# A change to a kernel

A Trainium2 kernel in Tile for eight cores. Each change is traced through the code before it is run; then its result is given, and at the end why.

## The inputs

From the reference program:

~~~python
D_MODEL = 1024
BATCH = 1
SEQ = 512
DEPTH = 2
GRID_W = 64
HEAD_DIM = 64
EPS = 1e-6
NA_HEADS = 6
NA_WIN_H = 8
NA_WIN_W = 16
A_WIDTH = NA_HEADS * HEAD_DIM
MLA_HEADS = 6
MLA_Q_RANK = 256
MLA_KV_RANK = 128
MLA_NOPE = 64
MLA_ROPE = 32
MLA_QK = MLA_NOPE + MLA_ROPE
MLA_V = 64
B_WIDTH = MLA_HEADS * MLA_V
ROPE_THETA = 10000.0
Q_BLOCK = 128
CONV_GROUPS = 4
CONV_CH = CONV_GROUPS * HEAD_DIM
CONV_W = 3
C_WIDTH = CONV_CH
D_MIX = A_WIDTH + B_WIDTH + C_WIDTH
IN_SIZES = (A_WIDTH, A_WIDTH, A_WIDTH, MLA_Q_RANK, MLA_KV_RANK, MLA_ROPE, C_WIDTH, C_WIDTH, C_WIDTH)
IN_COLS = sum(IN_SIZES)
N_EXPERTS = 16
EXPERT_FF = 1024
CAPACITY_FACTOR = 2
kernel_name = 'hybrid_natten_mla_shortconv_ec_moe'
_drawn_inputs = setup_float32
def setup_float32(seed: int = 0) -> dict:
    key = jax.random.key(0)
    ks = jax.random.split(key, 22)
    f32 = jnp.float32
    def nrm(k, shape, scale):
        return jax.random.normal(k, shape, f32) * scale
    def gain(k, shape):
        return 1.0 + 0.05 * jax.random.normal(k, shape, f32)
    res_scale = (2 * DEPTH) ** -0.5
    return {
        'x': nrm(ks[0], (BATCH, SEQ, D_MODEL), 1.0),
        'norm_mix': gain(ks[1], (DEPTH, D_MODEL)),
        'w_in': nrm(ks[2], (DEPTH, D_MODEL, IN_COLS), D_MODEL ** -0.5),
        'q_norm_a': gain(ks[3], (DEPTH, HEAD_DIM)),
        'k_norm_a': gain(ks[4], (DEPTH, HEAD_DIM)),
        'rpb': nrm(ks[5], (DEPTH, NA_HEADS, 2 * NA_WIN_H - 1, 2 * NA_WIN_W - 1), 0.1),
        'cq_norm': gain(ks[6], (DEPTH, MLA_Q_RANK)),
        'w_uq': nrm(ks[7], (DEPTH, MLA_Q_RANK, MLA_HEADS * MLA_QK), MLA_Q_RANK ** -0.5),
        'ckv_norm': gain(ks[8], (DEPTH, MLA_KV_RANK)),
        'w_ukv': nrm(ks[9], (DEPTH, MLA_KV_RANK, MLA_HEADS * (MLA_NOPE + MLA_V)), MLA_KV_RANK ** -0.5),
        'q_norm_b': gain(ks[10], (DEPTH, MLA_QK)),
        'k_norm_b': gain(ks[11], (DEPTH, MLA_QK)),
        'conv_w': nrm(ks[12], (DEPTH, CONV_W, CONV_CH), CONV_W ** -0.5),
        'out_norm': gain(ks[13], (DEPTH, D_MIX)),
        'w_out': nrm(ks[14], (DEPTH, D_MIX, D_MODEL), D_MIX ** -0.5 * res_scale),
        'norm_ffn': gain(ks[15], (DEPTH, D_MODEL)),
        'w_router': nrm(ks[16], (DEPTH, D_MODEL, N_EXPERTS), D_MODEL ** -0.5),
        'b_router': nrm(ks[17], (DEPTH, N_EXPERTS), 0.01),
        'w_gate': nrm(ks[18], (DEPTH, N_EXPERTS, D_MODEL, EXPERT_FF), D_MODEL ** -0.5),
        'w_up': nrm(ks[19], (DEPTH, N_EXPERTS, D_MODEL, EXPERT_FF), D_MODEL ** -0.5),
        'w_down': nrm(ks[20], (DEPTH, N_EXPERTS, EXPERT_FF, D_MODEL), EXPERT_FF ** -0.5),
    }
def setup_float32(seed=0):
    import zlib
    import numpy as np
    out = dict(_drawn_inputs(seed))
    spreads = {}
    factors = {'b_router': 22.387}
    for name, (base, spread) in spreads.items():
        noise = np.random.default_rng([zlib.crc32(name.encode()), seed]).standard_normal(out[name].shape)
        drawn = base * np.exp(spread * noise) if base else spread * noise
        out[name] = jnp.asarray(drawn.astype(out[name].dtype))
    for name, factor in factors.items():
        out[name] = (out[name] * factor).astype(out[name].dtype)
    return out
def setup_inputs():
    return {k: jnp.asarray(v).astype(jnp.bfloat16) for k, v in setup_float32(0).items()}
~~~

## The kernel

This version passes the check below. Parts that the changes do not touch are left out, as marked.

~~~python
import ml_dtypes
import numpy as np
import concourse.bass as bass
from concourse import mybir
F32 = mybir.dt.float32
BF = mybir.dt.bfloat16
ALU = mybir.AluOpType
AF = mybir.ActivationFunctionType
AX = mybir.AxisListType
ALL = ("core_a", "core_b", "hbm")
GROUPS = [list(range(8))]
NEG = -30000.0
EPS = 1e-6
NRING = 13
def input_shard_spec():
    s = (None, ALL, None, None)
    return {"w_gate": s, "w_up": s, "w_down": s, "conv_w": (None, None, ALL)}
def _consts():
    bfd = ml_dtypes.bfloat16
    p = np.arange(128)
    hi, lo = p // 64, p % 64
    ident = np.eye(128, dtype=np.float32)
    iota = np.broadcast_to(np.arange(64, dtype=np.float32), (128, 64))
    cl, r = lo // 8, lo % 8
    krsel = np.zeros((128, 64), np.float32)
    for i in range(32):
        krsel[i, i] = 1.0
        krsel[(i + 16) % 32, 32 + i] = 1.0
    cbf = np.concatenate([ident, iota, krsel], axis=1).astype(bfd)
    oneh = np.zeros((8, 248), np.float32)
    for rr in range(8):
        oneh[7 - rr, 120 + rr] = 1.0
    J = (lo[:, None] == lo[None, :]).astype(np.float32)
    M0 = J * (hi[:, None] == 0)
    M1 = J * (hi[:, None] == 1)
    BO = (hi[:, None] == hi[None, :]).astype(np.float32)
    I2 = (lo[:, None] == np.arange(64)[None, :]).astype(np.float32)
    R = np.arange(8)
    idx = (r[None, :64] * 64 + R[:, None] * 8 + cl[None, :64]).astype(np.float32)
    idxrow = np.broadcast_to(idx.reshape(1, 512), (128, 512))
    idxcol = idx[:, lo].T
    nn = np.where(hi == 0, 256.0, 128.0)[:, None]
    one = np.ones((128, 1))
    eps = np.concatenate([nn * EPS, np.sqrt(nn), one * EPS, one * 64 * EPS, one * 96 * EPS, one * 256 * EPS, one * 384 * EPS, one], axis=1)
    cf = np.concatenate([J, eps, BO, M0, M1, I2, np.ones((128, 128)), idxcol], axis=1).astype(np.float32)
    inv = 10000.0 ** (-np.arange(16, dtype=np.float32) / 16)
    T = np.arange(4)[None, :] * 128 + p[:, None]
    s = (T % 8) * 64 + T // 8
    ang = s[:, :, None].astype(np.float32) * inv[None, None, :]
    co, si = np.cos(ang), np.sin(ang)
    rot = np.concatenate([co, co, -si, si], axis=2).astype(np.float32)
    c = np.arange(4)[None, :] * 16 + p[:, None] // 8
    st = np.clip(c - 8, 0, 48)
    kc = np.arange(4)[:, None] * 16 - 8 + np.arange(32)[None, :]
    ok = (kc[None] >= st[:, :, None]) & (kc[None] < st[:, :, None] + 16)
    mask = np.repeat(np.where(ok, 0.0, NEG), 8, axis=2)
    return cbf, cf, oneh.astype(bfd), rot, mask.astype(bfd), idxrow.astype(np.float32).copy()
def bc(ap, n):
    return ap.unsqueeze(len(ap.shape)).to_broadcast(list(ap.shape) + [n])
def kernel(tc, ins, outs):
    nc = tc.nc
    V, A, G, T, SP = nc.vector, nc.scalar, nc.gpsimd, nc.tensor, nc.sync
    cbf_np, cf_np, oneh_np, rot_np, mask_np, idxrow_np = _consts()
    cbf_d = nc.inline_tensor(cbf_np, "cbf_c")
    cf_d = nc.inline_tensor(cf_np, "cf_c")
    oneh_d = nc.inline_tensor(oneh_np, "oneh_c")
    rot_d = nc.inline_tensor(rot_np, "rot_c")
    mask_d = nc.inline_tensor(mask_np, "mask_c")
    idxrow_d = nc.inline_tensor(idxrow_np, "idxrow_c")
    pid = nc.partition_id()
    hd = pid % 6
    cvD = [nc.dram_tensor(f"cvD{l}", [8, 32, 64], BF) for l in range(2)]
    def dap(name, off, dims):
        return bass.AP(ins[name], off, dims)
    def sync_dep(a, b):
        tc.add_manual_dep(a.ins, b.ins.name, mybir.DependencyInfo(mybir.DependencyClass.Sync, mybir.DependencyReason.DATA), reason="pace")
    with tc.sbuf_pool(name="sb", bufs=1) as sb, tc.sbuf_pool(name="wk", bufs=2) as wk, tc.sbuf_pool(name="f2p", bufs=4) as f2p, tc.sbuf_pool(name="rg", bufs=NRING) as rg, tc.psum_pool(name="pp", bufs=8) as pp:
        def ps(dt=F32):
            return pp.tile([128, 512 if dt == F32 else 1024], dt, name="ps", tag="ps")
        def f2(name):
            return f2p.tile([128, 512], F32, name=name, tag="f2")
        stream = []
        def wdma(out, in_):
            d = SP.dma_start(out=out, in_=in_)
            stream.append(d)
            if len(stream) > 3:
                sync_dep(d, stream[-4])
            return d
        ring = {}
# ... lines 90 to 95 left out
        def load_unit(u):
            w = rg.tile([128, 8, 512], BF, name="ring", tag="ring")
# ... lines 98 to 123 left out
            return ds
        def prefetch(n, gate=None):
            for _ in range(n):
                if nxt[0] < len(units):
                    ds = load_unit(units[nxt[0]])
                    if gate is not None:
                        for d in ds[:4]:
                            sync_dep(d, gate)
                        gate = None
                    nxt[0] += 1
        A.preload_act_table_set("natural_log_exp_and_others")
        xb = sb.tile([128, 512], BF, name="xb")
        xv = ins["x"][0].rearrange("(r n c) (h f) -> n h c r f", r=8, n=8, c=8, h=2)
        A.dma_start(out=xb[0:64, :], in_=xv[bass.ds(pid, 1), 0].squeeze(0))
        xd = SP.dma_start(out=xb[64:128, :], in_=xv[bass.ds(pid, 1), 1].squeeze(0))
        cf = sb.tile([128, cf_np.shape[1]], F32, name="cf")
        grow = sb.tile([128, 2, 2, 512], BF, name="grow")
        cbf = sb.tile([128, cbf_np.shape[1]], BF, name="cbf")
        A.dma_start(out=cf[:, 0:136], in_=cf_d[:, 0:136])
        for h in range(2):
            gd = A.dma_start(out=grow[h * 64:(h + 1) * 64, 0], in_=dap("norm_mix", h * 512, [[0, 64], [1024, 2], [1, 512]]))
        A.dma_start(out=cbf[:], in_=cbf_d[:, :])
        prefetch(1)
        prefetch(1, gd)
        prm = sb.tile([32, 128], BF, name="prm")
        G.memset(prm[:], 0.0)
        G.dma_start(out=prm[0:4, :], in_=ins["cq_norm"][:, :].rearrange("l (h p) -> (l h) p", p=128))
        G.dma_start(out=prm[4:6, :], in_=ins["ckv_norm"][:, :])
        wuq_b = sb.tile([128, 2, 2, 96], BF, name="wuq_b")
        for l in range(2):
            G.dma_start(out=wuq_b[:, l], in_=ins["w_uq"][l].rearrange("(k p) c -> p k c", p=128)[:, :, bass.ds(hd * 96, 96)])
        wukv = sb.tile([128, 2, 128], BF, name="wukv")
        G.dma_start(out=wukv[:], in_=ins["w_ukv"][:, :, bass.ds(hd * 128, 128)].rearrange("l p c -> p l c"))
        G.dma_start(out=prm[6:8, 0:64], in_=ins["q_norm_a"][:, :])
        G.dma_start(out=prm[8:10, 0:64], in_=ins["k_norm_a"][:, :])
        G.dma_start(out=prm[10:12, 0:96], in_=ins["q_norm_b"][:, :])
        G.dma_start(out=prm[12:14, 0:96], in_=ins["k_norm_b"][:, :])
        G.dma_start(out=prm[14:20, 0:32], in_=ins["conv_w"][:, :, :].rearrange("l t c -> (l t) c"))
        G.dma_start(out=prm[20:24, :], in_=dap("out_norm", 768, [[1024, 2], [128, 2], [1, 128]]))
        prg = sb.tile([12, 128], BF, name="prg")
# ... lines 164 to 166 left out
        SP.dma_start(out=cf[:, 136:], in_=cf_d[:, 136:])
        rot = f2("rot")
        SP.dma_start(out=rot[:, 0:256].rearrange("p (b c) -> p b c", b=4), in_=rot_d[:, :, :])
        ropg = sb.tile([128, 2, 2, 32], BF, name="ropg")
        for i, nm in enumerate(("q_norm_b", "k_norm_b")):
            SP.dma_start(out=ropg[:, i], in_=dap(nm, 64, [[0, 128], [96, 2], [1, 32]]))
        w16 = sb.tile([8, 2, 6, 248], BF, name="w16", tag="bigB")
        for l in range(2):
            SP.dma_start(out=w16[:, l], in_=dap("rpb", l * 2790, [[31, 8], [465, 6], [1, 248]]))
        oneh = sb.tile([8, 248], BF, name="oneh")
        SP.dma_start(out=oneh[:], in_=oneh_d[:, :])
        mask = sb.tile([128, 4, 256], BF, name="mask", tag="Sm")
        SP.dma_start(out=mask[:], in_=mask_d[:, :, :])
        brow = sb.tile([128, 2, 16], BF, name="brow")
        wr = sb.tile([128, 2, 8, 16], BF, name="wr")
        idxrow = f2("idxrow")
        def late_params(gate):
            d = SP.dma_start(out=brow[:], in_=dap("b_router", 0, [[0, 128], [16, 2], [1, 16]]))
            sync_dep(d, gate)
            for l in range(2):
                SP.dma_start(out=wr[:, l], in_=ins["w_router"][l].rearrange("(k p) e -> p k e", p=128))
            for h in range(2):
                SP.dma_start(out=grow[h * 64:(h + 1) * 64, 1], in_=dap("norm_ffn", h * 512, [[0, 64], [1024, 2], [1, 512]]))
            SP.dma_start(out=idxrow[:], in_=idxrow_d[:, :])
        J = cf[:, 0:128]
        neps, sqn, e1, e64, e96, e256, e384, ec1 = (cf[:, 128 + i:129 + i] for i in range(8))
        BO = cf[:, 136:264]
        M = [cf[:, 264:392], cf[:, 392:520]]
# ... lines 195 to 197 left out
        ident = cbf[:, 0:128]
        iota = cbf[:, 128:192]
        krsel = cbf[0:32, 192:256]
        x = sb.tile([128, 512], F32, name="x")
        V.tensor_copy(x[:], xb[:])
        def allgather(out_ap, in_ap, pat, key="repeat"):
            with tc.collective(replica_groups=GROUPS, shared_outs=[out_ap], sems=1) as cc:
                inc = cc.remote_dma_broadcast_einops(out_ap, in_ap, remote_sem=cc.sems[0], **{key: pat})
                cc.wait_inc(cc.sems[0], inc if isinstance(inc, int) else 16, acquire=[out_ap])
        def rsq(out, in_, bias, scale=1.0):
            A.activation(out, in_, AF.Ln, bias=bias, scale=scale)
            A.activation(out, out, AF.Exp, scale=-0.5)
        def norm(gi, l):
            junk = wk.tile([128, 512], BF, name="junk", tag="junk")
            ss = wk.tile([128, 1], F32, name="ss", tag="ss")
            A.activation(junk[:], x[:], AF.Square, scale=1.0 / 32.0, accum_out=ss[:])
            p = ps()
            T.matmul(p[:, 0:1], lhsT=J, rhs=ss[:], start=True, stop=True)
            r = wk.tile([128, 1], F32, name="r", tag="r")
            rsq(r[:], p[:, 0:1], e1)
            hn = sb.tile([128, 512], BF, name="hn", tag="hn")
            V.scalar_tensor_tensor(out=hn[:], in0=x[:], scalar=r[:], in1=grow[:, gi, l, :], op0=ALU.mult, op1=ALU.mult)
            pt = ps(BF)
            for c in range(4):
                T.transpose(pt[:, c * 128:(c + 1) * 128], hn[:, c * 128:(c + 1) * 128], ident)
            hT = sb.tile([128, 4, 128], BF, name="hT", tag="hT")
            V.tensor_copy(hT[:].rearrange("p c t -> p (c t)"), pt[:, 0:512])
            return hn, hT
        def softmax(S, n, lsum, j):
            nm = wk.tile([128, 1], F32, name="nm", tag="nm")
            V.tensor_reduce(out=nm[:], in_=S[:, 0:n], axis=AX.X, op=ALU.max, negate=True)
            P = wk.tile([128, 512], BF, name="P", tag="P")
            A.activation(P[:, 0:n], S[:, 0:n], AF.Exp, bias=nm[:], accum_out=lsum[:, j:j + 1])
            return P
        X = sb.tile([128, 256], BF, name="Xc")
        G.memset(X[64:128, 0:128], 0.0)
        kTa = sb.tile([64, 640], BF, name="kTa")
        G.memset(kTa[:, 0:64], 0.0)
        G.memset(kTa[:, 576:640], 0.0)
        vx = sb.tile([128, 4, 64], BF, name="vx")
        G.memset(vx[0:64, 3], 0.0)
        G.memset(vx[64:128, 0], 0.0)
        up = sb.tile([32, 528], BF, name="up")
        G.memset(up[:, 0:1], 0.0)
        G.memset(up[:, 527:528], 0.0)
        pc = sb.tile([128, 32], F32, name="pc")
        pg = sb.tile([128, 12], F32, name="pg")
        gka = sb.tile([64, 2], F32, name="gka")
        gkb = sb.tile([96, 2], F32, name="gkb")
        gcv = sb.tile([128, 4], F32, name="gcv")
        dgw = sb.tile([32, 6, 32], BF, name="dgw")
        rope = sb.tile([128, 2, 2, 4, 64], F32, name="rope")
        wuq = sb.tile([128, 2, 2, 128], BF, name="wuq")
        w16t = sb.tile([8, 2, 47, 8], BF, name="w16t")
        biasM = sb.tile([128, 2, 4, 256], BF, name="biasM")
        tau = sb.tile([128, 8, 512], BF, name="tau")
        def derive():
            pt = ps(BF)
            T.transpose(pt[:, 0:32], prm[:], ident[0:32, 0:32])
            T.transpose(pt[:, 32:44], prg[:], ident[0:12, 0:12])
            V.tensor_copy(pc[:], pt[:, 0:32])
            V.tensor_scalar(out=pg[:], in0=pt[:, 32:44], scalar1=384.0 ** 0.5, scalar2=None, op0=ALU.mult)
            for l in range(2):
                for k in range(2):
                    for (o0, o1, i0, i1) in ((0, 96, 0, 96), (96, 112, 80, 96), (112, 128, 64, 80)):
                        V.tensor_scalar(out=wuq[:, l, k, o0:o1], in0=wuq_b[:, l, k, i0:i1], scalar1=pc[:, 2 * l + k:2 * l + k + 1], scalar2=None, op0=ALU.mult)
                V.tensor_scalar(out=wukv[:, l], in0=wukv[:, l], scalar1=pc[:, 4 + l:5 + l], scalar2=None, op0=ALU.mult)
            V.tensor_tensor(out=gka[:], in0=pc[0:64, 6:8], in1=pc[0:64, 8:10], op=ALU.mult)
            V.tensor_scalar(out=gka[:], in0=gka[:], scalar1=8.0, scalar2=None, op0=ALU.mult)
            V.memset(gkb[:], 96.0 ** 0.5)
            V.tensor_tensor(out=gkb[0:64, :], in0=pc[0:64, 10:12], in1=pc[0:64, 12:14], op=ALU.mult)
            V.tensor_scalar(out=gkb[0:64, :], in0=gkb[0:64, :], scalar1=96.0 ** 0.5, scalar2=None, op0=ALU.mult)
            V.tensor_scalar(out=gcv[:], in0=pc[:, 20:24], scalar1=16.0, scalar2=None, op0=ALU.mult)
            for t in range(6):
                V.tensor_scalar(out=dgw[:, t], in0=ident[0:32, 0:32], scalar1=pc[0:32, 14 + t:15 + t], scalar2=None, op0=ALU.mult)
            rv = rot[:, 0:256].rearrange("p (b c) -> p b c", b=4)
            for l in range(2):
                for i in range(2):
                    for o0, o1, i0, i1 in ((0, 32, 0, 32), (32, 48, 16, 32), (48, 64, 0, 16)):
                        G.tensor_tensor(out=rope[:, i, l, :, o0:o1], in0=rv[:, :, o0:o1], in1=ropg[:, i, l, i0:i1].unsqueeze(1).to_broadcast([128, 4, i1 - i0]), op=ALU.mult)
            V.memset(w16t[:], 0.0)
        def derive_bias(l):
            V.tensor_copy(w16t[:, l, 8:39], w16[:, l, bass.ds(hd, 1), :].squeeze(1).rearrange("p (k o) -> p o k", k=8))
            pb = ps()
            for c in range(16):
                T.matmul(pb[:, 0:256], lhsT=oneh[:, 120 - 8 * c:248 - 8 * c], rhs=w16t[:, l, 15 - c:47 - c, :].rearrange("p o k -> p (o k)"), start=(c == 0), stop=(c == 15))
            V.tensor_tensor(out=biasM[:, l], in0=mask[:], in1=pb[:, 0:256].unsqueeze(1).to_broadcast([128, 4, 256]), op=ALU.add)
        def derive_tau():
            for R in range(8):
                V.tensor_scalar(out=tau[:, R, :], in0=idxrow[:], scalar1=idxcol[:, R:R + 1], scalar2=-1e-36, op0=ALU.is_lt, op1=ALU.mult)
        for l in range(2):
            wl, wn = ring["lat", l], ring["na", l]
            hn, hT = norm(0, l)
            agT = sb.tile([128, 8, 4, 128], BF, name="agT", tag="bigA")
            allgather(agT[:].rearrange("p r c t -> p r (c t)"), hT[:].rearrange("p c t -> p (c t)"), "R p f -> S p R f")
            def hk(k):
                return hT[:, k % 4, (k // 4) * 64:(k // 4) * 64 + 64]
            def ak(R, k):
                return agT[:, R, k % 4, (k // 4) * 64:(k // 4) * 64 + 64]
            P3 = ps()
            for k in range(8):
                T.matmul(P3[0:64, 0:256], lhsT=hk(k), rhs=wl[:, k, 0:256], start=(k == 0), stop=(k == 7))
                T.matmul(P3[64:128, 128:288], lhsT=hk(k), rhs=wl[:, k, 256:416], start=(k == 0), stop=(k == 7))
            st = wk.tile([128, 1], F32, name="st", tag="st")
            junk = wk.tile([128, 512], BF, name="junk", tag="junk")
            A.activation(junk[0:64, 0:256], P3[0:64, 0:256], AF.Square, accum_out=st[0:64, :])
            A.activation(junk[64:128, 0:128], P3[64:128, 128:256], AF.Square, accum_out=st[64:128, :])
            V.tensor_copy(X[64:128, 0:32], P3[64:128, 256:288])
            rc_ = wk.tile([128, 1], F32, name="rc_", tag="rc_")
# ... lines 307 to 312 left out
            cT = sb.tile([128, 256], BF, name="cT", tag="cT")
            V.tensor_copy(cT[:], pt[:, 0:256])
            agL = sb.tile([128, 8, 2, 128], BF, name="agL", tag="agL")
# ... lines 316 to 318 left out
            PA, PV = ps(), ps()
# ... lines 320 to 327 left out
            sqa = f2("sqa")
            A.activation(sqa[:], PA[:], AF.Square)
            ssa = wk.tile([128, 8], F32, name="ssa", tag="ssa")
            V.tensor_reduce(out=ssa[:], in_=sqa[:].rearrange("p (j c) -> p j c", j=8), axis=AX.X, op=ALU.add)
            ra_ = wk.tile([128, 8], F32, name="ra_", tag="ra_")
            rsq(ra_[:], ssa[:], e64)
            ah = sb.tile([128, 8, 64], BF, name="ah", tag="ah")
            V.tensor_tensor(out=ah[:], in0=PA[:].rearrange("p (j c) -> p j c", j=8), in1=bc(ra_[:], 64), op=ALU.mult)
            PQ, PK = ps(), ps()
            for b in range(4):
                for k in range(2):
                    for g in range(2):
                        T.matmul(PQ[g * 64:g * 64 + 64, b * 128:b * 128 + 128], lhsT=agL[:, 2 * b + g, k, 0:64], rhs=wuq[:, l, k, :], start=(k == 0), stop=(k == 1))
                for g in range(2):
                    o = slice(g * 64, g * 64 + 64)
                    gate = T.matmul(PK[o, b * 128:b * 128 + 64], lhsT=agL[:, 2 * b + g, 1, 64:128], rhs=wukv[:, l, 0:64], start=True, stop=True)
                    T.matmul(PV[o, b * 128 + 64:b * 128 + 128], lhsT=agL[:, 2 * b + g, 1, 64:128], rhs=wukv[:, l, 64:128], start=True, stop=True)
                    T.matmul(PK[o, b * 128 + 64:b * 128 + 128], lhsT=agL[0:32, 2 * b + g, 0, 64:128], rhs=krsel, start=True, stop=True)
            if l == 0:
                late_params(gate)
                derive_bias(0)
            prefetch(5, gate)
            pta = ps(BF)
            for b in range(4):
                for i in range(2):
                    T.transpose(pta[0:64, i * 512 + b * 128:i * 512 + b * 128 + 128], ah[:, 2 * b + i, :], ident)
            qTa = sb.tile([64, 512], BF, name="qTa", tag="qTa")
            A.activation(kTa[:, 64:576], pta[0:64, 512:1024], AF.Copy, scale=gka[:, l:l + 1])
            V.tensor_copy(qTa[:], pta[0:64, 0:512])
            SA = [ps(), ps()]
# ... lines 358 to 361 left out
            PC = ps()
# ... lines 363 to 365 left out
            vN = sb.tile([128, 4, 2, 64], BF, name="vN", tag="vN")
# ... lines 367 to 369 left out
            qk = sb.tile([128, 2, 4, 96], BF, name="qk", tag="qk")
            rp = f2("rp")
            rpv = rp[:].rearrange("p (i b c) -> p i b c", i=2, b=4)
            ssb = wk.tile([128, 8], F32, name="ssb", tag="ssb")
# ... lines 374 to 380 left out
            rb = wk.tile([128, 8], F32, name="rb", tag="rb")
# ... lines 382 to 393 left out
            qTb = sb.tile([96, 512], BF, name="qTb", tag="qTb")
            kTb = sb.tile([96, 512], BF, name="kTb", tag="kTb")
            A.activation(kTb[:], ptb[0:96, 512:1024], AF.Copy, scale=gkb[:, l:l + 1])
            V.tensor_copy(qTb[:], ptb[0:96, 0:512])
            lsum = wk.tile([128, 8], F32, name="lsum", tag="lsum")
            O = ps()
            SM = [None] * 4
            def smla(b):
                SM[b] = ps()
                T.matmul(SM[b][:, :], lhsT=qTb[:, b * 128:b * 128 + 128], rhs=kTb[:], start=True, stop=True)
            smla(0)
            smla(1)
            nma = wk.tile([128, 4], F32, name="nma", tag="nma")
            for i in range(2):
                V.tensor_reduce(out=nma[:, 2 * i:2 * i + 2], in_=SA[i][:].rearrange("p (b k) -> p b k", b=2), axis=AX.X, op=ALU.max, negate=True)
            for b in range(4):
                P = wk.tile([128, 256], BF, name="Pa", tag="Pa")
# ... lines 411 to 415 left out
                PT = wk.tile([128, 2, 128], BF, name="PTa", tag="PTa")
# ... lines 417 to 427 left out
            PY = ps()
            for t in range(3):
                T.matmul(PY[0:32, :], lhsT=dgw[:, 3 * l + t, :], rhs=up[:, 8 * t:8 * t + 512], start=(t == 0), stop=(t == 2))
            yb = sb.tile([32, 512], BF, name="yb", tag="yb")
            V.tensor_tensor(out=yb[:], in0=PY[0:32, :], in1=bcs[0:32, :], op=ALU.mult)
            allgather(cvD[l][:, :, :], yb[:].rearrange("p (s f) -> p s f", s=8), "R p S f -> S R p f", key="rearrange")
            yv = sb.tile([128, 2, 64], BF, name="yv", tag="yv")
            SP.dma_start(out=yv[:], in_=cvD[l][:, :, :].rearrange("(h j) p f -> (j p) h f", h=2))
            for b in range(4):
                P = softmax(SM[b], 512, lsum, 2 * b + 1)
# ... lines 438 to 440 left out
                PT = wk.tile([128, 4, 128], BF, name="PT", tag="PT")
# ... lines 442 to 447 left out
            linv = wk.tile([128, 8], F32, name="linv", tag="linv")
            V.reciprocal(out=linv[:], in_=lsum[:])
            o = sb.tile([128, 4, 128], BF, name="o", tag="o")
            V.tensor_tensor(out=o[:].rearrange("p b (i c) -> p (b i) c", i=2), in0=O[:].rearrange("p (j c) -> p j c", j=8), in1=bc(linv[:], 64), op=ALU.mult)
            pt = ps(BF)
            for b in range(4):
                T.transpose(pt[:, b * 128:b * 128 + 128], o[:, b, :], ident)
            oT = sb.tile([128, 8, 64], BF, name="oT", tag="oT")
            V.tensor_copy(oT[:].rearrange("p s t -> p (s t)"), pt[:, 0:512])
            rcO = sb.tile([128, 8, 64], BF, name="rcO", tag="rcO")
            allgather(rcO[:], oT[:], "R p S f -> S p R f", key="rearrange")
            ysq = wk.tile([128, 2, 64], F32, name="ysq", tag="ysq")
            G.tensor_tensor(out=ysq[:], in0=yv[:], in1=yv[:], op=ALU.mult)
# ... lines 461 to 463 left out
            rcv = wk.tile([128, 64], F32, name="rcv", tag="rcv")
            rsq(rcv[:], pcv[:, 0:64], e256)
            yT = sb.tile([128, 2, 64], BF, name="yT", tag="yT")
            for h in range(2):
                V.scalar_tensor_tensor(out=yT[:, h, :], in0=yv[:, h, :], scalar=gcv[:, 2 * l + h:2 * l + h + 1], in1=rcv[:], op0=ALU.mult, op1=ALU.mult)
            if l == 0:
                derive_bias(1)
                derive_tau()
            sqo = f2("sqo")
            sqov = sqo[:, 0:384].rearrange("p (r t) -> p r t", r=6)
            gate = A.activation(sqov, rcO[:, 0:6, :], AF.Square)
            po = ps()
            for R in range(6):
                T.matmul(po[:, 0:64], lhsT=BO, rhs=sqov[:, R, :], start=(R == 0), stop=(R == 5))
            ro = wk.tile([128, 64], F32, name="ro", tag="ro")
            rsq(ro[:], po[:, 0:64], e384)
            mO = sb.tile([128, 6, 64], BF, name="mO", tag="mO")
            og = f2("og")
            ogv = og[:, 0:384].rearrange("p (r t) -> p r t", r=6)
            V.tensor_tensor(out=ogv, in0=rcO[:, 0:6, :], in1=bc(pg[:, 6 * l:6 * l + 6], 64), op=ALU.mult)
            V.tensor_tensor(out=mO[:], in0=ogv, in1=ro[:].unsqueeze(1).to_broadcast([128, 6, 64]), op=ALU.mult)
            prefetch(2, gate)
            wo = [ring["out", l, dh] for dh in range(2)]
            Y = ps()
            chunks = [(yT[:, h, :], 6 + h) for h in range(2)] + [(mO[:, R, :], R) for R in range(6)]
            for i, (lt, kk) in enumerate(chunks):
                for dh in range(2):
                    T.matmul(Y[dh * 64:dh * 64 + 64, :], lhsT=lt, rhs=wo[dh][:, kk, :], start=(i == 0), stop=(i == 7))
            V.tensor_tensor(out=x[:], in0=x[:], in1=Y[:], op=ALU.add)
            hn, hT = norm(1, l)
            L = ps()
            for d in range(2):
                for k in range(8):
                    T.matmul(L[d * 64:d * 64 + 64, 0:16], lhsT=hk(k), rhs=wr[:, l, k, :], start=(k == 0), stop=(k == 7))
            lg = wk.tile([128, 16], F32, name="lg", tag="lg")
            V.tensor_tensor(out=lg[:], in0=L[:, 0:16], in1=brow[:, l, :], op=ALU.add)
            nm = wk.tile([128, 1], F32, name="nm", tag="nm")
            V.tensor_reduce(out=nm[:], in_=lg[:], axis=AX.X, op=ALU.max, negate=True)
            ex = wk.tile([128, 8, 2], F32, name="ex", tag="ex")
            es = wk.tile([128, 1], F32, name="es", tag="es")
            A.activation(ex[:].rearrange("p s e -> p (s e)"), lg[:], AF.Exp, bias=nm[:], accum_out=es[:])
            rs = wk.tile([128, 1], F32, name="rs", tag="rs")
            V.reciprocal(out=rs[:], in_=es[:])
            affp = sb.tile([128, 8], F32, name="affp", tag="affp")
            for e in range(2):
                V.tensor_scalar(out=affp[e * 64:e * 64 + 64, :], in0=ex[e * 64:e * 64 + 64, :, e], scalar1=rs[e * 64:e * 64 + 64, :], scalar2=None, op0=ALU.mult)
            acol = sb.tile([128, 8], F32, name="acol", tag="acol")
            allgather(acol[:], affp[:], "R p S -> S p R", key="rearrange")
            agH = sb.tile([128, 8, 512], BF, name="agH", tag="bigB")
            allgather(agH[:], hn[:], "R p f -> S p R f")
            dgf = f2("dg")
            dg = dgf[:].rearrange("p (r t) -> p r t", r=8)
            gate = V.tensor_tensor(out=dg, in0=I2.unsqueeze(1).to_broadcast([128, 8, 64]), in1=bc(acol[:], 64), op=ALU.mult)
            A2 = ps()
            T.matmul(A2[:, :], lhsT=BO, rhs=dgf[:], start=True, stop=True)
            rk = sb.tile([128, 16], F32, name="rk", tag="rk")
            G.tensor_copy(rk[:, 8:16], acol[:])
            for R in range(8):
                junk = wk.tile([128, 512], BF, name="junk", tag="junk")
                rkop = V.scalar_tensor_tensor(out=junk[:], in0=A2[:, :], scalar=acol[:, R:R + 1], in1=tau[:, R, :], op0=ALU.subtract, op1=ALU.is_gt, accum_out=rk[:, R:R + 1])
                if R == 4:
                    gate = rkop
            prefetch(10, gate)
            D = ps()
            for e in range(2):
                T.matmul(D[:, e * 16:e * 16 + 16], lhsT=M[e], rhs=rk[:], start=True, stop=True)
            Ds = sb.tile([128, 2, 16], F32, name="Ds", tag="Ds")
            V.tensor_copy(Ds[:].rearrange("p e r -> p (e r)"), D[:, 0:32])
            Sm = sb.tile([128, 8, 2, 64], BF, name="Sm", tag="Sm")
            for e in range(2):
                V.tensor_tensor(out=Sm[:, :, e, :], in0=iota.unsqueeze(1).to_broadcast([128, 8, 64]), in1=bc(Ds[:, e, 0:8], 64), op=ALU.is_equal)
            abf = sb.tile([128, 8, 2], BF, name="abf", tag="abf")
            G.tensor_copy(abf[:].rearrange("p r e -> p e r"), Ds[:, :, 8:16])
            xsT = sb.tile([128, 8, 128], BF, name="xsT", tag="xsT")
            for dh in range(2):
                Gp = ps()
                for c in range(4):
                    for R in range(8):
                        T.matmul(Gp[:, c * 128:c * 128 + 128], lhsT=agH[dh * 64:dh * 64 + 64, R, c * 128:c * 128 + 128], rhs=Sm[dh * 64:dh * 64 + 64, R].rearrange("p e s -> p (e s)"), start=(R == 0), stop=(R == 7))
                if dh:
                    V.tensor_copy(xsT[:, 4:8, :].rearrange("p c t -> p (c t)"), Gp[:, :])
                else:
                    A.copy(xsT[:, 0:4, :].rearrange("p c t -> p (c t)"), Gp[:, :])
            Hgu = {}
            for nm_ in ("w_gate", "w_up"):
                for e in range(2):
                    H = Hgu[nm_, e] = ps()
# ... lines 551 to 555 left out
            for e in range(2):
# ... lines 557 to 561 left out
                h_ = wk.tile([128, 8, 64], BF, name="hTe", tag="hTe")
# ... lines 563 to 567 left out
            STm = sb.tile([128, 8, 64], BF, name="STm", tag="STm")
            A.copy(STm[:].rearrange("p r t -> p (r t)"), pt[:, 0:512])
            gp = ps()
            for R in range(8):
                T.matmul(gp[:, 0:2], lhsT=Sm[0:64, R].rearrange("p e s -> p (e s)"), rhs=abf[0:64, R, :], start=(R == 0), stop=(R == 7))
            gc = sb.tile([128, 1], F32, name="gc", tag="gc")
            for e in range(2):
                V.tensor_scalar(out=gc[e * 64:e * 64 + 64, :], in0=gp[e * 64:e * 64 + 64, e:e + 1], scalar1=1.0, scalar2=None, op0=ALU.mult)
            ysg = sb.tile([128, 1024], BF, name="ysg", tag="ysg")
            for dh in range(2):
                Yp = ps()
                for f in range(8):
                    for e in range(2):
                        T.matmul(Yp[e * 64:e * 64 + 64, :], lhsT=hTe[e][:, f, :], rhs=ring["w_down", l, e, dh][:, f, :], start=(f == 0), stop=(f == 7))
                if dh:
                    V.tensor_scalar(out=ysg[:, 512:1024], in0=Yp[:, :], scalar1=gc[:], scalar2=None, op0=ALU.mult)
                else:
                    A.activation(ysg[:, 0:512], Yp[:, :], AF.Copy, scale=gc[:])
            cs = sb.tile([128, 8, 512], BF, name="cs", tag="bigA")
            for S in range(8):
                C = ps()
                for dh in range(2):
                    T.matmul(C[dh * 64:dh * 64 + 64, :], lhsT=STm[:, S, :], rhs=ysg[:, dh * 512:dh * 512 + 512], start=True, stop=True)
                if S % 2:
                    V.tensor_copy(cs[:, S, :], C[:, :])
                else:
                    A.copy(cs[:, S, :], C[:, :])
            rc = sb.tile([128, 8, 512], BF, name="rc", tag="bigB")
            allgather(rc[:], cs[:], "R p S f -> S p R f", key="rearrange")
            Xp = ps()
            for R in range(8):
                gate = T.matmul(Xp[:, :], lhsT=ident, rhs=rc[:, R, :], start=(R == 0), stop=(R == 7))
            if l == 0:
                V.tensor_tensor(out=x[:], in0=x[:], in1=Xp[:, :], op=ALU.add)
            else:
                V.tensor_tensor(out=xb[:], in0=x[:], in1=Xp[:, :], op=ALU.add)
        fin = sb.tile([128, 8, 512], BF, name="fin", tag="bigA")
        allgather(fin[:], xb[:], "R p f -> S p R f")
        ov = outs[0][0].rearrange("(r n c) (h f) -> h c n r f", r=8, n=8, c=8, h=2)
        for h in range(2):
            for c in range(8):
                eng = (SP, A)[c % 2]
                eng.dma_start(out=ov[h, c].rearrange("n r f -> r n f"), in_=fin[h * 64 + c * 8:h * 64 + c * 8 + 8])
~~~

## The check

Each version is built for the chip and then run in the instruction-level simulator with its race detector on. The run must end, and the outputs must be finite and agree with the reference within bounds. A version can fail by a data race, a semaphore race, a deadlock, NaN or inf, wrong values, a read of memory that it has not written, or a refusal by the build. The simulator fills memory that was never written with NaN and refuses most reads of bytes that still belong to an earlier tile. Tile gives a tile its slot at its first write; tiles of one tag take their slots in the order in which the code first writes them, while other ready work may be reordered; a deadlock over slots is found when the kernel is built.

## Change 1, to the kernel above

~~~diff
--- before.py
+++ after.py
@@ -59,7 +59,7 @@
     return ap.unsqueeze(len(ap.shape)).to_broadcast(list(ap.shape) + [n])
 def kernel(tc, ins, outs):
     nc = tc.nc
-    V, A, G, T, SP = nc.vector, nc.scalar, nc.gpsimd, nc.tensor, nc.sync
+    V, A, G, SP = nc.vector, nc.scalar, nc.gpsimd, nc.sync
     cbf_np, cf_np, oneh_np, rot_np, mask_np, idxrow_np = _consts()
     cbf_d = nc.inline_tensor(cbf_np, "cbf_c")
     cf_d = nc.inline_tensor(cf_np, "cf_c")
@@ -74,7 +74,7 @@
         return bass.AP(ins[name], off, dims)
     def sync_dep(a, b):
         tc.add_manual_dep(a.ins, b.ins.name, mybir.DependencyInfo(mybir.DependencyClass.Sync, mybir.DependencyReason.DATA), reason="pace")
-    with tc.sbuf_pool(name="sb", bufs=1) as sb, tc.sbuf_pool(name="wk", bufs=2) as wk, tc.sbuf_pool(name="f2p", bufs=4) as f2p, tc.sbuf_pool(name="rg", bufs=NRING) as rg, tc.psum_pool(name="pp", bufs=8) as pp:
+    with tc.sbuf_pool(name="sb", bufs=1) as sb, tc.sbuf_pool(name="wk", bufs=2) as wk, tc.sbuf_pool(name="f2p", bufs=4) as f2p, tc.sbuf_pool(name="rg", bufs=NRING) as rg, tc.psum_pool(name="pp", bufs=7) as pp, tc.psum_pool(name="pw", bufs=1) as pw:
         def ps(dt=F32):
             return pp.tile([128, 512 if dt == F32 else 1024], dt, name="ps", tag="ps")
         def f2(name):
@@ -134,15 +134,15 @@
         A.preload_act_table_set("natural_log_exp_and_others")
         xb = sb.tile([128, 512], BF, name="xb")
         xv = ins["x"][0].rearrange("(r n c) (h f) -> n h c r f", r=8, n=8, c=8, h=2)
-        A.dma_start(out=xb[0:64, :], in_=xv[bass.ds(pid, 1), 0].squeeze(0))
-        xd = SP.dma_start(out=xb[64:128, :], in_=xv[bass.ds(pid, 1), 1].squeeze(0))
         cf = sb.tile([128, cf_np.shape[1]], F32, name="cf")
         grow = sb.tile([128, 2, 2, 512], BF, name="grow")
         cbf = sb.tile([128, cbf_np.shape[1]], BF, name="cbf")
         A.dma_start(out=cf[:, 0:136], in_=cf_d[:, 0:136])
+        A.dma_start(out=xb[0:64, :], in_=xv[bass.ds(pid, 1), 0].squeeze(0))
         for h in range(2):
-            gd = A.dma_start(out=grow[h * 64:(h + 1) * 64, 0], in_=dap("norm_mix", h * 512, [[0, 64], [1024, 2], [1, 512]]))
-        A.dma_start(out=cbf[:], in_=cbf_d[:, :])
+            gd = SP.dma_start(out=grow[h * 64:(h + 1) * 64, 0], in_=dap("norm_mix", h * 512, [[0, 64], [1024, 2], [1, 512]]))
+        SP.dma_start(out=xb[64:128, :], in_=xv[bass.ds(pid, 1), 1].squeeze(0))
+        gd = A.dma_start(out=cbf[:], in_=cbf_d[:, :])
         prefetch(1)
         prefetch(1, gd)
         prm = sb.tile([32, 128], BF, name="prm")
@@ -207,12 +207,39 @@
         def rsq(out, in_, bias, scale=1.0):
             A.activation(out, in_, AF.Ln, bias=bias, scale=scale)
             A.activation(out, out, AF.Exp, scale=-0.5)
+        wps = pw.tile([128, 512], F32, name="warm")
+        lastpe = [None]
+        class PE:
+            @staticmethod
+            def matmul(*a, **k):
+                lastpe[0] = nc.tensor.matmul(*a, **k)
+                return lastpe[0]
+            @staticmethod
+            def transpose(*a, **k):
+                lastpe[0] = nc.tensor.transpose(*a, **k)
+                return lastpe[0]
+        T = PE
+        def warm(n, after=None):
+            with tc.issue_after(lastpe[0].ins):
+                for i in range(n):
+                    w = nc.tensor.matmul(wps[:], lhsT=ident, rhs=grow[:, 0].rearrange("p l f -> p (l f)")[:, 0:512], start=True, stop=True)
+                    if after is not None and i == 0:
+                        sync_dep(w, after)
+            lastpe[0] = w
         def norm(gi, l):
             junk = wk.tile([128, 512], BF, name="junk", tag="junk")
             ss = wk.tile([128, 1], F32, name="ss", tag="ss")
-            A.activation(junk[:], x[:], AF.Square, scale=1.0 / 32.0, accum_out=ss[:])
+            for h in range(2):
+                o = slice(h * 64, h * 64 + 64)
+                if gi == 1 or l == 0:
+                    o = slice(0, 128)
+                    if h:
+                        break
+                A.activation(junk[o, :], x[o, :], AF.Square, scale=1.0 / 32.0, accum_out=ss[o, :])
             p = ps()
             T.matmul(p[:, 0:1], lhsT=J, rhs=ss[:], start=True, stop=True)
+            if gi or l:
+                warm(5)
             r = wk.tile([128, 1], F32, name="r", tag="r")
             rsq(r[:], p[:, 0:1], e1)
             hn = sb.tile([128, 512], BF, name="hn", tag="hn")
@@ -222,6 +249,7 @@
                 T.transpose(pt[:, c * 128:(c + 1) * 128], hn[:, c * 128:(c + 1) * 128], ident)
             hT = sb.tile([128, 4, 128], BF, name="hT", tag="hT")
             V.tensor_copy(hT[:].rearrange("p c t -> p (c t)"), pt[:, 0:512])
+            warm(2)
             return hn, hT
         def softmax(S, n, lsum, j):
             nm = wk.tile([128, 1], F32, name="nm", tag="nm")
@@ -298,6 +326,11 @@
             for k in range(8):
                 T.matmul(P3[0:64, 0:256], lhsT=hk(k), rhs=wl[:, k, 0:256], start=(k == 0), stop=(k == 7))
                 T.matmul(P3[64:128, 128:288], lhsT=hk(k), rhs=wl[:, k, 256:416], start=(k == 0), stop=(k == 7))
+            if l == 0:
+                derive_bias(0)
+                derive_bias(1)
+            else:
+                warm(6)
             st = wk.tile([128, 1], F32, name="st", tag="st")
             junk = wk.tile([128, 512], BF, name="junk", tag="junk")
             A.activation(junk[0:64, 0:256], P3[0:64, 0:256], AF.Square, accum_out=st[0:64, :])
@@ -334,19 +367,20 @@
             ah = sb.tile([128, 8, 64], BF, name="ah", tag="ah")
             V.tensor_tensor(out=ah[:], in0=PA[:].rearrange("p (j c) -> p j c", j=8), in1=bc(ra_[:], 64), op=ALU.mult)
             PQ, PK = ps(), ps()
+            gate = None
             for b in range(4):
                 for k in range(2):
                     for g in range(2):
                         T.matmul(PQ[g * 64:g * 64 + 64, b * 128:b * 128 + 128], lhsT=agL[:, 2 * b + g, k, 0:64], rhs=wuq[:, l, k, :], start=(k == 0), stop=(k == 1))
                 for g in range(2):
                     o = slice(g * 64, g * 64 + 64)
-                    gate = T.matmul(PK[o, b * 128:b * 128 + 64], lhsT=agL[:, 2 * b + g, 1, 64:128], rhs=wukv[:, l, 0:64], start=True, stop=True)
+                    gk = T.matmul(PK[o, b * 128:b * 128 + 64], lhsT=agL[:, 2 * b + g, 1, 64:128], rhs=wukv[:, l, 0:64], start=True, stop=True)
+                    gate = gate or gk
                     T.matmul(PV[o, b * 128 + 64:b * 128 + 128], lhsT=agL[:, 2 * b + g, 1, 64:128], rhs=wukv[:, l, 64:128], start=True, stop=True)
                     T.matmul(PK[o, b * 128 + 64:b * 128 + 128], lhsT=agL[0:32, 2 * b + g, 0, 64:128], rhs=krsel, start=True, stop=True)
             if l == 0:
                 late_params(gate)
-                derive_bias(0)
-            prefetch(5, gate)
+            prefetch(6, gate)
             pta = ps(BF)
             for b in range(4):
                 for i in range(2):
@@ -454,6 +488,7 @@
                 T.transpose(pt[:, b * 128:b * 128 + 128], o[:, b, :], ident)
             oT = sb.tile([128, 8, 64], BF, name="oT", tag="oT")
             V.tensor_copy(oT[:].rearrange("p s t -> p (s t)"), pt[:, 0:512])
+            warm(10)
             rcO = sb.tile([128, 8, 64], BF, name="rcO", tag="rcO")
             allgather(rcO[:], oT[:], "R p S f -> S p R f", key="rearrange")
             ysq = wk.tile([128, 2, 64], F32, name="ysq", tag="ysq")
@@ -466,15 +501,13 @@
             yT = sb.tile([128, 2, 64], BF, name="yT", tag="yT")
             for h in range(2):
                 V.scalar_tensor_tensor(out=yT[:, h, :], in0=yv[:, h, :], scalar=gcv[:, 2 * l + h:2 * l + h + 1], in1=rcv[:], op0=ALU.mult, op1=ALU.mult)
-            if l == 0:
-                derive_bias(1)
-                derive_tau()
             sqo = f2("sqo")
             sqov = sqo[:, 0:384].rearrange("p (r t) -> p r t", r=6)
             gate = A.activation(sqov, rcO[:, 0:6, :], AF.Square)
             po = ps()
             for R in range(6):
                 T.matmul(po[:, 0:64], lhsT=BO, rhs=sqov[:, R, :], start=(R == 0), stop=(R == 5))
+            warm(4)
             ro = wk.tile([128, 64], F32, name="ro", tag="ro")
             rsq(ro[:], po[:, 0:64], e384)
             mO = sb.tile([128, 6, 64], BF, name="mO", tag="mO")
@@ -482,7 +515,7 @@
             ogv = og[:, 0:384].rearrange("p (r t) -> p r t", r=6)
             V.tensor_tensor(out=ogv, in0=rcO[:, 0:6, :], in1=bc(pg[:, 6 * l:6 * l + 6], 64), op=ALU.mult)
             V.tensor_tensor(out=mO[:], in0=ogv, in1=ro[:].unsqueeze(1).to_broadcast([128, 6, 64]), op=ALU.mult)
-            prefetch(2, gate)
+            prefetch(4, gate)
             wo = [ring["out", l, dh] for dh in range(2)]
             Y = ps()
             chunks = [(yT[:, h, :], 6 + h) for h in range(2)] + [(mO[:, R, :], R) for R in range(6)]
@@ -490,11 +523,15 @@
                 for dh in range(2):
                     T.matmul(Y[dh * 64:dh * 64 + 64, :], lhsT=lt, rhs=wo[dh][:, kk, :], start=(i == 0), stop=(i == 7))
             V.tensor_tensor(out=x[:], in0=x[:], in1=Y[:], op=ALU.add)
+            warm(5)
+            if l == 0:
+                derive_tau()
             hn, hT = norm(1, l)
             L = ps()
             for d in range(2):
                 for k in range(8):
                     T.matmul(L[d * 64:d * 64 + 64, 0:16], lhsT=hk(k), rhs=wr[:, l, k, :], start=(k == 0), stop=(k == 7))
+            warm(10)
             lg = wk.tile([128, 16], F32, name="lg", tag="lg")
             V.tensor_tensor(out=lg[:], in0=L[:, 0:16], in1=brow[:, l, :], op=ALU.add)
             nm = wk.tile([128, 1], F32, name="nm", tag="nm")
@@ -516,24 +553,35 @@
             gate = V.tensor_tensor(out=dg, in0=I2.unsqueeze(1).to_broadcast([128, 8, 64]), in1=bc(acol[:], 64), op=ALU.mult)
             A2 = ps()
             T.matmul(A2[:, :], lhsT=BO, rhs=dgf[:], start=True, stop=True)
-            rk = sb.tile([128, 16], F32, name="rk", tag="rk")
-            G.tensor_copy(rk[:, 8:16], acol[:])
+            rk = sb.tile([128, 2, 8], F32, name="rk", tag="rk")
+            G.tensor_copy(rk[:, :, 4:8], acol[:].rearrange("p (h r) -> p h r", h=2))
+            D = ps()
+            Ds = sb.tile([128, 2, 2, 8], F32, name="Ds", tag="Ds")
+            Sm = sb.tile([128, 8, 2, 64], BF, name="Sm", tag="Sm")
             for R in range(8):
                 junk = wk.tile([128, 512], BF, name="junk", tag="junk")
-                rkop = V.scalar_tensor_tensor(out=junk[:], in0=A2[:, :], scalar=acol[:, R:R + 1], in1=tau[:, R, :], op0=ALU.subtract, op1=ALU.is_gt, accum_out=rk[:, R:R + 1])
+                rkop = V.scalar_tensor_tensor(out=junk[:], in0=A2[:, :], scalar=acol[:, R:R + 1], in1=tau[:, R, :], op0=ALU.subtract, op1=ALU.is_gt, accum_out=rk[:, R // 4, R % 4:R % 4 + 1])
+                if R in (0, 2, 4, 6):
+                    warm(3, rkop)
                 if R == 4:
                     gate = rkop
+                if R % 4 == 3:
+                    h = R // 4
+                    for e in range(2):
+                        T.matmul(D[:, h * 16 + e * 8:h * 16 + e * 8 + 8], lhsT=M[e], rhs=rk[:, h, :], start=True, stop=True)
+                    (V.tensor_copy if h else A.copy)(Ds[:, h].rearrange("p e r -> p (e r)"), D[:, h * 16:h * 16 + 16])
+                    if h:
+                        V.tensor_tensor(out=Sm[:, 4:8], in0=iota.unsqueeze(1).unsqueeze(1).to_broadcast([128, 4, 2, 64]), in1=bc(Ds[:, h, :, 0:4].rearrange("p e r -> p r e"), 64), op=ALU.is_equal)
+                    else:
+                        sd = sb.tile([128, 4, 2, 64], BF, name="sd", tag="sd")
+                        for i in range(4):
+                            for e in range(2):
+                                A.activation(sd[:, i, e, :], iota, AF.Abs, scale=-1.0, bias=Ds[:, 0, e, i:i + 1])
+                        A.activation(Sm[:, 0:4], sd[:], AF.Relu, scale=-1.0, bias=ec1)
+            warm(5)
             prefetch(10, gate)
-            D = ps()
-            for e in range(2):
-                T.matmul(D[:, e * 16:e * 16 + 16], lhsT=M[e], rhs=rk[:], start=True, stop=True)
-            Ds = sb.tile([128, 2, 16], F32, name="Ds", tag="Ds")
-            V.tensor_copy(Ds[:].rearrange("p e r -> p (e r)"), D[:, 0:32])
-            Sm = sb.tile([128, 8, 2, 64], BF, name="Sm", tag="Sm")
-            for e in range(2):
-                V.tensor_tensor(out=Sm[:, :, e, :], in0=iota.unsqueeze(1).to_broadcast([128, 8, 64]), in1=bc(Ds[:, e, 0:8], 64), op=ALU.is_equal)
             abf = sb.tile([128, 8, 2], BF, name="abf", tag="abf")
-            G.tensor_copy(abf[:].rearrange("p r e -> p e r"), Ds[:, :, 8:16])
+            G.tensor_copy(abf[:].rearrange("p (h r) e -> p h e r", h=2), Ds[:, :, :, 4:8])
             xsT = sb.tile([128, 8, 128], BF, name="xsT", tag="xsT")
             for dh in range(2):
                 Gp = ps()
@@ -574,33 +622,41 @@
             for e in range(2):
                 V.tensor_scalar(out=gc[e * 64:e * 64 + 64, :], in0=gp[e * 64:e * 64 + 64, e:e + 1], scalar1=1.0, scalar2=None, op0=ALU.mult)
             ysg = sb.tile([128, 1024], BF, name="ysg", tag="ysg")
+            cs = sb.tile([128, 8, 512], BF, name="cs", tag="bigA")
+            rc = sb.tile([128, 8, 512], BF, name="rc", tag="bigB")
+            Yp = [ps(), ps()]
+            def down(dh, f0, f1):
+                for f in range(f0, f1):
+                    for e in range(2):
+                        T.matmul(Yp[dh][e * 64:e * 64 + 64, :], lhsT=hTe[e][:, f, :], rhs=ring["w_down", l, e, dh][:, f, :], start=(f == 0), stop=(f == 7))
+            def combine(dh):
+                o = slice(dh * 64, dh * 64 + 64)
+                for S2 in range(4):
+                    C = ps()
+                    for g in range(2):
+                        T.matmul(C[g * 64:g * 64 + 64, :], lhsT=STm[:, 2 * S2 + g, :], rhs=ysg[:, dh * 512:dh * 512 + 512], start=True, stop=True)
+                    A.copy(cs[o, 2 * S2, :], C[0:64, :])
+                    last = V.tensor_copy(cs[o, 2 * S2 + 1, :], C[64:128, :])
+                allgather(rc[o], cs[o], "R p S f -> S p R f", key="rearrange")
+                return last
+            down(0, 0, 8)
+            A.activation(ysg[:, 0:512], Yp[0][:, :], AF.Copy, scale=gc[:])
+            down(1, 0, 4)
+            combine(0)
+            down(1, 4, 8)
+            V.tensor_scalar(out=ysg[:, 512:1024], in0=Yp[1][:, :], scalar1=gc[:], scalar2=None, op0=ALU.mult)
+            last = combine(1)
+            warm(6, last)
+            Xp = ps()
             for dh in range(2):
-                Yp = ps()
-                for f in range(8):
-                    for e in range(2):
-                        T.matmul(Yp[e * 64:e * 64 + 64, :], lhsT=hTe[e][:, f, :], rhs=ring["w_down", l, e, dh][:, f, :], start=(f == 0), stop=(f == 7))
-                if dh:
-                    V.tensor_scalar(out=ysg[:, 512:1024], in0=Yp[:, :], scalar1=gc[:], scalar2=None, op0=ALU.mult)
-                else:
-                    A.activation(ysg[:, 0:512], Yp[:, :], AF.Copy, scale=gc[:])
-            cs = sb.tile([128, 8, 512], BF, name="cs", tag="bigA")
-            for S in range(8):
-                C = ps()
-                for dh in range(2):
-                    T.matmul(C[dh * 64:dh * 64 + 64, :], lhsT=STm[:, S, :], rhs=ysg[:, dh * 512:dh * 512 + 512], start=True, stop=True)
-                if S % 2:
-                    V.tensor_copy(cs[:, S, :], C[:, :])
-                else:
-                    A.copy(cs[:, S, :], C[:, :])
-            rc = sb.tile([128, 8, 512], BF, name="rc", tag="bigB")
-            allgather(rc[:], cs[:], "R p S f -> S p R f", key="rearrange")
-            Xp = ps()
-            for R in range(8):
-                gate = T.matmul(Xp[:, :], lhsT=ident, rhs=rc[:, R, :], start=(R == 0), stop=(R == 7))
-            if l == 0:
-                V.tensor_tensor(out=x[:], in0=x[:], in1=Xp[:, :], op=ALU.add)
-            else:
-                V.tensor_tensor(out=xb[:], in0=x[:], in1=Xp[:, :], op=ALU.add)
+                o = slice(dh * 64, dh * 64 + 64)
+                for R in range(8):
+                    T.matmul(Xp[o, :], lhsT=ident[o, o], rhs=rc[o, R, :], start=(R == 0), stop=(R == 7))
+                dst = x if l == 0 else xb
+                V.tensor_tensor(out=dst[o, :], in0=x[o, :], in1=Xp[o, :], op=ALU.add)
+                if dh == 0:
+                    warm(3)
+            warm(4)
         fin = sb.tile([128, 8, 512], BF, name="fin", tag="bigA")
         allgather(fin[:], xb[:], "R p f -> S p R f")
         ov = outs[0][0].rearrange("(r n c) (h f) -> h c n r f", r=8, n=8, c=8, h=2)
~~~

### Trace

1. The diff, in order.
   - `T` leaves the engine tuple. It returns later as the class `PE`, which records `lastpe`.
   - Pool `pp` goes from 8 to 7 banks, and pool `pw` takes one.
   - The loads of `xb`, `grow` and `cbf` are reordered, and `gd` becomes the `cbf` load.
   - `warm` writes `wps` from `ident` and `grow[:, 0]`.
   - `norm` may square in halves.
   - `derive_bias(0)` and `derive_bias(1)` move to just after the P3 matmuls.
   - `gate` becomes the first PK matmul. Prefetch counts go 5 to 6 and 2 to 4.
   - `derive_tau` moves to after the update of `x`.
   - `rk`, `Ds` and `D` split by R halves. A new tile `sd` appears, and half of `Sm` is built on ScalarE.
   - The down projection, combine, gather of `rc` and sum in `Xp` are split by `dh`.

2. The name `T`. It is bound by `T = PE` before `norm`, `derive` and the layer loop. The printed users of `T` all execute after that line. `load_unit` is partly left out, but its printed lines do not use `T`. The first `warm` comes after a `T.matmul` or transpose in `norm`, so `lastpe[0]` is not None.

3. `warm`. Its rhs is `grow[:, 0]` viewed as `[128, 1024]`, with columns 0 to 511. Both halves of those rows are loaded by the two SP loads. `ident` is `cbf[:, 0:128]`, which is loaded too. The output is 512 fp32, one bank, with `start=True`, and nobody reads it. Could `sync_dep(w, after)` form a cycle? `rkop` reads only `A2`, `acol` and `tau`, and none of those comes from a warm matmul, so no edge returns through its inputs.

4. PSUM slots with 7. Places with printed totals: `A2` and `D` are live together, two banks. The down stage holds `Yp[0]` and `Yp[1]` plus the rotating `C`; `Yp[0]` is free once `ysg[:, 0:512]` is written. The attention stage holds `O`, up to four SM, and `SA`, and some of its lines are left out (358-361, 411-427), so that total cannot be formed.

5. `norm`. For l=0, or gi=1, h=0 takes partitions 0:128 and h=1 breaks. For l=1, gi=0 the trips take 0:64 and 64:128. All 128 entries of `ss` are written in both cases.

6. The moved `derive_bias`. It first does `V.tensor_copy(w16t[:, l, 8:39], ...)`, which fills indices 8 to 38 of 47. The matmuls read `w16t[:, l, 15 - c:47 - c, :]`.
   - c=0 reads 15 to 46.
   - c=7 reads 8 to 39.
   - c=15 reads 0 to 31.

   So indices 39 to 46 and 0 to 7 are read as well. Who writes those? The only printed writer is `V.memset(w16t[:], 0.0)`, the last line of `derive()`.

7. Is `derive()` called before the new call site? Its `def` stands after `tau`. From there to `for l in range(2):` every line is printed (`derive_bias`, `derive_tau`), with no call. Inside the loop `wl, wn`, `norm`, `agT`, `allgather`, `hk`, `ak`, `P3` and its matmuls are all printed, again with no call. The new `derive_bias(0)` and `derive_bias(1)` follow immediately.

   The first omitted lines after the `def` are 307 to 312, behind `rc_`, then 316 to 318 behind `agL`. The call must be in an omitted part after line 306, since `wuq` and `dgw` are written only in `derive` and are needed by PQ and PY. Omitted lines before the `def` (195-197 and earlier) cannot call a function not yet defined. In the old order `derive_bias(0)` stood after PQ and PK, which read `wuq`, so `derive` was already behind it. In the new order it is not.

8. Could the scheduler or an earlier tile rescue the read? Tile takes dependencies from program order. The `memset`, now after the copy and the matmul reads in the code, becomes a later write that waits for those reads, so it cannot be pulled ahead of them. `w16t` is in `sb` with bufs=1 under its own tag, so no earlier tile filled its slot. Indices 39 to 46 are never written when c=0, l=0 streams them as moving data. The read is certain on every schedule. The fill is NaN, and a product with a zero of `oneh` would not cancel it, so `pb` and `biasM` would carry NaN afterwards.

9. Other inputs of the moved block. `w16`, `oneh` and `mask` are loaded by SP before the loop, so those are written. `mask` shares the tag `Sm`, and `Sm` is first written much later.

10. `derive_tau`. `idxrow` is loaded in `late_params`, still before the new place. It holds one of 4 f2 slots through `sqo` and `og`, at most three live by the printed lines. `tau` is read first at R=0 of the ranking, after the move.

11. Rank halves. At R=3, `rk[:, 0, 0:4]` is from `accum_out` and `rk[:, 0, 4:8]` from the GpSimd copy, so all 8 columns are written. `D` columns 0:8 and 8:16 take h=0, and 16:24 and 24:32 take h=1. Each `start=True` matmul stands alone, so cleared bits do no harm: the Trainium skill's PSUM page says that `first_mm` clears bits and not data. `Sm[:, 0:4]` = relu(1 − |rank − iota|), which is 1 on equality and 0 for other integers.

12. Combine and `Xp`. `C` is two column tiles, 2·S2 and 2·S2+1, copied into 64 partitions of `cs`. The two halves of `cs` and `rc` are disjoint. `Xp` takes row tile 0:64 and then row tile 64:128 of the array in one bank, a pairing that the PSUM page warns about when simultaneous. Between them ScalarE plays no part, but VectorE reads `Xp[0:64]` after the dh=0 matmuls, and the same-bank serialisation of engines puts the dh=1 matmuls behind that read. They are therefore not in flight together.

13. Weighing. The unseen attention slots leave a possible doubt only. The read of `w16t` edges before their `memset` is certain and early, in layer 0 before any attention score. The forecast is that the version fails there, on memory never written; the NaN that would follow is its consequence.

Verdict before the run: it reads memory that it has not written, or goes out of bounds (chance of passing: 4 in 100).

### Result

The version read memory that it had not written, or went out of bounds.

~~~text
concourse.bass_interp.WorkerFailure: Worker process crashed during simulation: 1 (exit code 1), 2 (exit code 1), 4 (exit code 1), 5 (exit code 1), 6 (exit code 1), 7 (exit code 1), 8 (exit code 1)
Worker 1 raised RuntimeError: Attempt to read data for sbuf tensor w16t_198 (id: 37) accessed memory that's partially uninitialized
(The other workers' errors are in this exception's `raised`, and on stderr.)
~~~

## Trying a fix

Steps 6 to 8 found this fault. The message's `w16t_198` is the tile `w16t`: indices 0 to 7 and 39 to 46 have no writer before `derive_bias(0)` reads them. A repair can put the zeroing ahead of both calls; next to the tile's declaration it precedes every use and leaves the calls early.

~~~diff
--- before.py
+++ after.py
@@ -278,4 +278,5 @@
         wuq = sb.tile([128, 2, 2, 128], BF, name="wuq")
         w16t = sb.tile([8, 2, 47, 8], BF, name="w16t")
+        V.memset(w16t[:], 0.0)
         biasM = sb.tile([128, 2, 4, 256], BF, name="biasM")
         tau = sb.tile([128, 8, 512], BF, name="tau")
@@ -304,5 +305,4 @@
                     for o0, o1, i0, i1 in ((0, 32, 0, 32), (32, 48, 16, 32), (48, 64, 0, 16)):
                         G.tensor_tensor(out=rope[:, i, l, :, o0:o1], in0=rv[:, :, o0:o1], in1=ropg[:, i, l, i0:i1].unsqueeze(1).to_broadcast([128, 4, i1 - i0]), op=ALU.mult)
-            V.memset(w16t[:], 0.0)
         def derive_bias(l):
             V.tensor_copy(w16t[:, l, 8:39], w16[:, l, bass.ds(hd, 1), :].squeeze(1).rearrange("p (k o) -> p o k", k=8))
~~~

The memset fills all 47 indices of both layers before the copy overwrites 8 to 38, so every window from `15 - c` to `47 - c` reads written bytes. The other inputs, `w16`, `oneh` and `mask`, are loaded before the loop. No tile is added, and the failing version had already reached simulation, so slots held. The remaining risk is a fault that this early stop hid, most likely in the split gathers of `rc`, the row tiles of `Xp` or the ranking halves. Chance of passing: 85 in 100.

The patched version passed the check.

The run confirms the cause and the order of the cure: with the zeroing beside the tile's declaration the version passed, though it was not run on a chip. The patch cures the fault. It gives up no part of the change, since both `derive_bias` calls keep their early place. The risks that the forecast listed did not show, and no printed line needs the same mend.

## Why change 1 failed

The deciding rule comes from the message and the code: a matmul's read of its moving data needs a writer earlier in program order for every byte, padding included. Before the change `derive_bias(0)` stood after PQ and PK; PQ needs the `wuq` that `derive` writes, and PK the `wukv` that it scales, so the fill already lay behind it.

On a chip the bias would take in whatever SBUF held at those entries wherever `oneh` selects them. Entry i stands for a column distance of i − 23, so the unfilled entries lie outside every 16-wide window, where `mask` adds -30000: by the code, only NaN, infinity or a very large value left there would do harm; not run.

The trace in hindsight. The forecast was right. Steps 6 and 7 decided it: the window against the copied range, and the call that must lie behind the new place. The exact position of that call rests on left-out lines, bounded by the `def` and the printed stretch.

Step 7 is loose in "PQ and PK, which read `wuq`": only PQ reads `wuq`, and PK reads `wukv`, which `derive` also scales, so the conclusion stands.

The attention slots of step 4 are settled too: a deadlock over slots is found when the kernel is built, and this version was built and reached the simulation; the patched version keeps those lines and ran to the end.

To carry over. When a call is moved earlier, list every range its reads cover, including the padding around the part it fills itself, and check that the fill of that padding still comes before it in program order, particularly when the fill sits in another helper.
